# A change to a kernel

A Trainium2 kernel in raw Bass. Each change is traced through the code before it is run; then its result is given, and at the end why.

## The inputs

From the reference program:

~~~python
D_MODEL = 1024
BATCH = 1
SEQ = 256
DEPTH = 2
HEAD_DIM = 64
N_FOX = 6
N_DSA = 5
N_SB = 5
N_IDX_HEADS = 8
IDX_DIM = 64
TOPK_MAX = 256
N_MEM = 256
N_CA_HEADS = 4
CA_HEAD_DIM = 128
D_FF = 2816
ROPE_THETA = 10000.0
Q_BLOCK = 128
NORM_EPS = 1e-6
N_BRANCH = 3
HALF_STEP = 0.5
FGATE_BIAS_OFFSET = 3.0
FOX_W = N_FOX * HEAD_DIM
DSA_W = N_DSA * HEAD_DIM
SB_W = N_SB * HEAD_DIM
CA_W = N_CA_HEADS * CA_HEAD_DIM
IN_SPLITS = (3 * FOX_W, N_FOX, 3 * DSA_W, N_IDX_HEADS * IDX_DIM, IDX_DIM, N_IDX_HEADS, 3 * SB_W, N_BRANCH * D_MODEL)
D_IN = 3 * FOX_W + N_FOX + 3 * DSA_W + N_IDX_HEADS * IDX_DIM + IDX_DIM + N_IDX_HEADS + 3 * SB_W + N_BRANCH * D_MODEL
MIX_WIDTH = D_MODEL
SSD_HEADS = 8
SSD_HEAD_DIM = 64
SSD_INNER = SSD_HEADS * SSD_HEAD_DIM
SSD_GROUPS = 2
SSD_STATE = 128
SSD_CONV = 4
SSD_CHUNK = 256
SSD_XBC = SSD_INNER + 2 * SSD_GROUPS * SSD_STATE
SC_HEADS = 4
SC_HEAD_DIM = 64
SC_WIDTH = SC_HEADS * SC_HEAD_DIM
SC_CONV = 3
NSA_HEADS = 4
NSA_HEAD_DIM = 64
def setup_inputs(seed=0):
    out = dict(first_inputs(seed))
    for name, value in second_inputs(seed + 1).items():
        if name != "x":
            out[name + "_2"] = value
    return out
def setup_inputs(seed=0):
    import zlib
    import numpy as np
    out = dict(_drawn_inputs(seed))
    spreads = {}
    factors = {'ca_norm': 6.855,
     'mem_norm': 6.093,
     'ssd_d_2': 5.052,
     'ssd_norm_w_2': 3.205,
     'cmp_k_pos_2': 64.0,
     'cmp_v_pos_2': 28.475,
     'ffn_norm_w_2': 3.147,
     'ffn_conv_b_2': 3.199,
     'final_norm_w_2': 8.691,
     'ffn2_norm': 3.374}
    for name, (base, spread) in spreads.items():
        noise = np.random.default_rng([zlib.crc32(name.encode()), seed]).standard_normal(out[name].shape)
        drawn = base * np.exp(spread * noise) if base else spread * noise
        out[name] = jnp.asarray(drawn.astype(out[name].dtype))
    for name, factor in factors.items():
        out[name] = (out[name] * factor).astype(out[name].dtype)
    return out
~~~

## The kernel

This version passes the check below. Parts that the changes do not touch are left out, as marked.

~~~python
import numpy as np
import concourse.bass as bass
from concourse import mybir
from contextlib import ExitStack
F32 = mybir.dt.float32
I32 = mybir.dt.int32
ALU = mybir.AluOpType
ACT = mybir.ActivationFunctionType
AX = mybir.AxisListType
P = 128
D = 1024
S = 256
T = S // P
C = D // P
DEPTH = 2
HD = 64
N_FOX, N_DSA, N_SB, N_IDX = 6, 5, 5, 8
FOX_W, DSA_W, SB_W = N_FOX * HD, N_DSA * HD, N_SB * HD
CA_H, CA_W = 4, 512
# ... lines 20 to 27 left out
O_FQ, O_FK, O_FV = 0, FOX_W, 2 * FOX_W
# ... lines 29 to 38 left out
Z_Z, Z_X = 0, SSD_W
# ... lines 40 to 47 left out
N_CMP = (S - CMP_BLOCK) // CMP_STRIDE + 1
def constants():
    i = np.arange(P)
    inc = (i[:, None] <= i[None, :]).astype(np.float32)
    rot = np.zeros((P, P), np.float32)
# ... lines 53 to 94 left out
class Banks:
# ... lines 96 to 105 left out
    def released(self, name="dve_released"):
        return self.n.value(name) + sum(p == name for p in self.pending)
def build(nc, io, out, plan, found):
    const_at, _ = constants()
    n_const = sum(w for _, w in const_at.values())
    ctx = ExitStack()
    with ctx:
# ... lines 113 to 122 left out
        rope = sb("rope", [P, 2, 2, S])
# ... lines 124 to 134 left out
        a4 = sb("a4", [P, 4, S])
# ... lines 136 to 139 left out
        bank = [ctx.enter_context(nc.psum_tensor(f"bank{i}", [P, 512], F32)) for i in range(8)]
        def K(name, a=0, b=None):
            o, w = const_at[name]
            return consts[:, o + a:o + (w if b is None else b)]
# ... lines 144 to 170 left out
        hsT = cw(C, S)
# ... lines 172 to 176 left out
        V_F, V_FF, V_D = 0, FOX_W, FOX_W + N_FOX
# ... lines 178 to 180 left out
        oT = ca(C, S)
        xr = ca(2, S)
        ca = Carve(arena)
        cqT, ckT, cv, coT = ca(CA_H, S), ca(CA_H, S), ca(T, CA_W), ca(CA_H, S)
# ... lines 185 to 189 left out
        yT = ca(C, S)
        pcT = ca(NSA_H, S)
        xr2 = ca(2, S)
# ... lines 193 to 196 left out
        mT0 = g3[:, 0:C * S]
# ... lines 198 to 205 left out
        lf, lfn, lf2, lf3, cq = (cs_(T, 8) for _ in range(5))
# ... lines 207 to 211 left out
        sem = {name: ctx.enter_context(nc.semaphore(name)) for name in (
            [f"weights_in{r}" for r in range(RING)]
            + ["ident_in", "x_in0", "x_in1", "consts_in",
# ... lines 215 to 219 left out
               "proj_done",
# ... lines 221 to 230 left out
               "sums_ready",
               "mean_summed",
# ... lines 233 to 238 stand in the diff
               "mem_squared", "mem_rstd_done", "mem_scaled", "mem_ready", "memg_ready",
               "softplus_in", "softplus_out",
# ... lines 241 to 248 left out
        def seen(engine, kind):
            i = seen_at.get((engine, kind), 0)
            seen_at[engine, kind] = i + 1
            return bank[where[kind][i]]
        UP1 = ([("fq", i, O_FQ + P * i, P) for i in range(3)] + [("fk", i, O_FK + P * i, P) for i in range(3)]
# ... lines 254 to 259 left out
        ROPED = ("iq", "ik", "dq", "dk")
        TOK1 = [[(O_FV, 256, V_F)],
# ... lines 262 to 264 left out
        UP2 = ([("z", i, Z_Z + P * i, P) for i in range(4)] + [("xbc", i, Z_X + P * i, P) for i in range(8)]
               + [("sc", i, Z_SC + P * i, P) for i in range(6)] + [("nq", i, Z_Q + P * i, P) for i in range(2)]
               + [("kv", 0, Z_KC, P), ("ks", 0, Z_KS, -HD), ("kw", 0, Z_KW, -HD)])
# ... lines 268 to 276 left out
        def tile_parts(tiles):
            parts = []
            for j, (_, _, o, w) in enumerate(tiles):
                parts += [(j * P, o, -w), (j * P - w, o, -w)] if w < 0 else [(j * P, o, w)]
            return parts
        def tok_parts(cols):
            parts, a = [], 0
            for o, w, _ in cols:
                parts.append((a, o, w))
# ... lines 286 to 290 left out
        class Loader:
            def __init__(self, sp, n):
                self.sp, self.n, self.g, self.used = sp, n, 0, [None] * RING
            def slot(self, used_by):
                last = self.used.pop(0)
                self.used.append(used_by)
# ... lines 297 to 320 left out
            def ffn(self, w_gu, w_down, l, ff):
                for f in range(-(-ff // P)):
                    width = min(P, ff - f * P)
# ... lines 324 to 326 left out
        def _(sp):
# ... lines 328 to 330 left out
            xr_ = io["x"][0].rearrange("(t p) d -> p t d", p=P)
# ... lines 332 to 397 left out
        def _(pe):
            n = Counts()
            banks = Banks(n, where)
            slots = Slots(n)
            def free(kind, releaser="dve_released"):
                last = banks.oldest()
                if last:
                    pe.wait_ge(sem[last[0]], last[1])
                return bank[banks.take(kind, releaser)]
# ... lines 407 to 415 left out
            def tok(b, t, view, width, src):
                for c in range(C):
                    mm = pe.matmul(b[:, 0:width], src[:, c, t * P:(t + 1) * P], view[:, c, 0:width],
                                   start=(c == 0), stop=(c == C - 1))
# ... lines 420 to 435 left out
            def down(src, chunks, ready, last_rows=P):
# ... lines 437 to 449 left out
                for s in range(tail):
                    view = load(s)
                    for k in (2 * s, 2 * s + 1):
                        pe.wait_ge(*ready(k))
                        for m in range(C):
# ... lines 455 to 464 left out
            def ffn(ff, between=None, gated=True):
                n_f = -(-ff // P)
                base = banks.released("gu_ready")
                for f in range(n_f):
                    width = min(P, ff - f * P)
# ... lines 470 to 474 left out
                    for half in range(2):
                        b = free("up_done", "gu_ready" if gated and half else "dve_released")
                        up(b, view, half * P, width, xg if 2 * f < EARLY else hT, first=(f == 0 and half == 0))\
                            .then_inc(sem["up_done"], 1)
                        norm_step(2 * f + half)
                    if between:
                        between(f)
# ... lines 482 to 490 stand in the diff
                    pe.wait_ge(*loaded)
                    for j, (name, _, _, width) in enumerate(tiles):
                        w = P if width < 0 else width
                        k = 2 * i + j
                        if k == EARLY:
                            h_known()
# ... lines 497 to 516 stand in the diff
                pe.wait_ge(*loaded)
                for t in range(T):
                    b = free(kind, releaser)
                    tok(b, t, view, width, src).then_inc(sem[kind], 1)
            def gate_tiles(count):
                for _ in range(count // 2):
# ... lines 523 to 525 left out
                    for j in range(2):
                        b = free("gate_done", "act_released")
                        up(b, view, j * P, P, hT).then_inc(sem["gate_done"], 1)
            def turn(p, h_n):
                for h in range(h_n):
                    b = free("pt_done", "act_released")
# ... lines 532 to 534 left out
            def weigh(b, p0, v, pt, start=True, stop=True):
                pe.matmul(b[p0:p0 + HD, 0:S], v[0], pt[:, 0:S], start=start, stop=False, skip_group_check=True)
                return pe.matmul(b[p0:p0 + HD, P:S], v[1], pt[:, S:TRI], start=False, stop=stop, skip_group_check=True)
            def mem_turn(f):
                if f == 14:
                    pe.wait_ge(sem["mem_scaled"], n("mem_scaled"))
                    for k in range(4):
                        b = free("attn_done")
# ... lines 543 to 546 left out
                        mm.then_inc(sem["attn_done"], 1)
                if f in (16, 18):
                    l = (f - 16) // 2
                    pe.wait_ge(sem["rows2_in"], 16 * VEC2_DMAS * DEPTH)
                    b = free("attn_done")
                    for g in range(4):
                        mm = pe.transpose(b[:, g * P:(g + 1) * P], rows2[:, l, g, :], ident)
                    mm.then_inc(sem["attn_done"], 1)
            def attention1():
                pe.wait_ge(sem["dve_released"], banks.released())
                for h in range(N_SB):
                    b = free("attn_done")
# ... lines 559 to 561 left out
                      .then_inc(sem["attn_done"], 1)
                gate_tiles(6)
                pe.wait_ge(sem["operand_ready"], n("operand_ready"))
                for h in range(N_SB):
                    b = free("attn_done")
                    pe.matmul(b[:, 0:S], K("after"), LS[:, h, 0:S], start=True, stop=False, skip_group_check=True)
                    pe.matmul(b[:, P:S], ones, LS[:, h, S:TRI], start=False, stop=True, skip_group_check=True)
                    pe.matmul(b[:, S:TRI], K("after"), LS[:, h, S:TRI], start=True, stop=True)\
                      .then_inc(sem["attn_done"], 1)
                pe.wait_ge(sem["operand_ready"], n("operand_ready"))
                b = free("attn_done")
                pe.matmul(b[:, 0:8], incl, lf[:, 0, :], start=True, stop=True)
                pe.matmul(b[:, 8:16], ones, lf[:, 0, :], start=True, stop=False)
                pe.matmul(b[:, 8:16], incl, lf[:, 1, :], start=False, stop=True).then_inc(sem["attn_done"], 1)
                gate_tiles(4)
                pe.wait_ge(sem["operand_ready"], n("operand_ready"))
                for i in range(3):
                    b = free("attn_done")
                    for h in range(2 * i, min(2 * i + 2, N_SB)):
                        p0 = HD if h == 4 else HD * (h % 2)
                        v = [vtok[:, t, V_S + HD * h:V_S + HD * (h + 1)] for t in range(T)]
                        mm = weigh(b, p0, v, zS[:, h, :])
                    mm.then_inc(sem["attn_done"], 1)
# ... lines 585 to 597 left out
                        mm.then_inc(sem["attn_done"], 1)
# ... lines 599 to 605 left out
                        mm.then_inc(sem["attn_done"], 1)
# ... lines 607 to 609 left out
                pe.wait_ge(sem["act_released"], banks.released("act_released"))
# ... lines 611 to 615 left out
                    mm.then_inc(sem["attn_done"], 1)
# ... lines 617 to 623 left out
                        mm.then_inc(sem["attn_done"], 1)
# ... lines 625 to 627 left out
                pe.wait_ge(sem["act_released"], banks.released("act_released"))
# ... lines 629 to 633 left out
                    mm.then_inc(sem["attn_done"], 1)
                pe.wait_ge(sem["dve_released"], banks.released())
                for m in range(C):
                    if m % 2 == 0:
                        view, loaded = slots.next(10)
                        view = view.rearrange("p (m k n) -> p m k n", m=2, k=C)
                        pe.wait_ge(*loaded)
                    w = view[:, m % 2, :, :]
                    for own, tail in (((0, 1, 2), None), ((3, 4), 0), ((5, 6), HD)):
                        b = free("proj_done")
# ... lines 644 to 649 left out
                        mm.then_inc(sem["proj_done"], 1)
                merged = n.value("operand_ready")
                down(hsT, C, lambda k: (sem["operand_ready"], merged + k + 1))
                n("operand_ready", C)
            def memory():
                pe.wait_ge(sem["memg_ready"], n("memg_ready"))
                for j in range(2):
# ... lines 657 to 659 left out
                    for i in range(2):
                        b = free("proj_done")
                        up(b, view, i * P, P, memG).then_inc(sem["proj_done"], 1)
# ... lines 663 to 665 left out
                for j in range(2):
# ... lines 667 to 669 left out
                    for i in range(2):
                        b = free("proj_done")
                        up(b, view, i * P, P, hT).then_inc(sem["proj_done"], 1)
                pe.wait_ge(sem["dve_released"], banks.released())
                for t in range(T):
                    for i in range(2):
                        b = free("attn_done")
# ... lines 677 to 680 left out
                        mm.then_inc(sem["attn_done"], 1)
# ... lines 682 to 684 left out
                for h in range(CA_H):
                    b = free("pt_done", "act_released")
# ... lines 687 to 691 left out
                pe.wait_ge(sem["act_released"], banks.released("act_released"))
                for h in range(CA_H):
                    b = free("attn_done")
                    for k in range(T):
                        mm = pe.matmul(b[:, 0:S], cv[:, k, h * P:(h + 1) * P], cpT[:, h, k * S:(k + 1) * S],
                                       start=(k == 0), stop=(k == T - 1))
                    mm.then_inc(sem["attn_done"], 1)
# ... lines 699 to 705 stand in the diff
                for half in range(2):
                    view, loaded = slots.next(2)
                    view = view.rearrange("p (j n) -> p j n", n=P)
                    pe.wait_ge(*loaded)
                    for b, p0 in ((bk, 0), (bv, HD)):
                        for j in range(16):
                            mm = pe.matmul(b[:, 0:N_CMP], view[p0:p0 + HD, j, :],
                                           cmpX[p0:p0 + HD, 16 * half + j, :],
# ... lines 714 to 716 left out
                for t in range(T):
                    b = free("attn_done")
                    for i in range(4):
                        mm = pe.transpose(b[:, i * P:(i + 1) * P], xbc[:, i, t * P:(t + 1) * P], ident)
                    mm.then_inc(sem["attn_done"], 1)
                for g in range(2):
                    b = free("attn_done")
                    pe.matmul(b[:, 0:S], xbc[:, 4 + g, 0:P], xbc[:, 6 + g, :], start=True, stop=True)
                    pe.matmul(b[:, S:TRI], xbc[:, 4 + g, P:S], xbc[:, 6 + g, P:S], start=True, stop=True)\
                      .then_inc(sem["attn_done"], 1)
                b = free("attn_done")
                pe.matmul(b[:, 0:8], incl, lf[:, 0, :], start=True, stop=True)
                pe.matmul(b[:, 8:16], ones, lf[:, 0, :], start=True, stop=False)
                pe.matmul(b[:, 8:16], incl, lf[:, 1, :], start=False, stop=True).then_inc(sem["attn_done"], 1)
                for h in range(SSD_H):
                    b = free("attn_done")
                    pe.matmul(b[:, 0:S], lf[:, 0, h:h + 1].to_broadcast([P, P]), K("upto"), start=True, stop=False,
                              skip_group_check=True)
                    pe.matmul(b[:, P:S], lf[:, 1, h:h + 1].to_broadcast([P, P]), incl, start=False, stop=True,
                              skip_group_check=True).then_inc(sem["attn_done"], 1)
                pe.wait_ge(sem["operand_ready"], n("operand_ready"))
                b = free("attn_done")
                pe.matmul(b[:, 0:N_CMP], w2s[:, layer[0], 0:P], hid[:, 0, 0:N_CMP], start=True, stop=True)
                pe.matmul(b[0:N_CMP, 16:16 + HD], hid[:, 1, 0:N_CMP], w2s[:, layer[0], P:P + HD],
                          start=True, stop=True).then_inc(sem["attn_done"], 1)
                pe.wait_ge(sem["dve_released"], banks.released())
                for g in sharing(NSA_H):
                    b = free("attn_done")
# ... lines 745 to 749 left out
                    mm.then_inc(sem["attn_done"], 1)
                for t in range(T):
                    w = P * (t + 1)
                    for kT in (ksT, kwT):
                        for g in sharing(NSA_H):
                            b = free("attn_done")
# ... lines 756 to 758 left out
                            mm.then_inc(sem["attn_done"], 1)
                pe.wait_ge(sem["operand_ready"], n("operand_ready"))
                for i in range(SSD_H // 2):
                    b = free("attn_done")
# ... lines 763 to 765 left out
                    mm.then_inc(sem["attn_done"], 1)
                pe.wait_ge(sem["operand_ready"], n("operand_ready"))
                b = free("attn_done")
# ... lines 769 to 772 left out
                mm.then_inc(sem["attn_done"], 1)
                pe.wait_ge(sem["operand_ready"], n("operand_ready"))
                for t in range(T):
                    b = free("pt_done", "act_released")
# ... lines 777 to 780 left out
                pe.wait_ge(sem["act_released"], banks.released("act_released"))
                for i in range(NSA_H // 2):
                    b = free("attn_done")
                    for h in (2 * i, 2 * i + 1):
                        p0 = HD * (h % 2)
                        pe.matmul(b[p0:p0 + HD, 0:S], vcs[0:N_CMP, :], pcT[0:N_CMP, h, :], start=True, stop=False,
# ... lines 787 to 789 left out
                        weigh(b, p0, vs, npT[:, h, :], start=False, stop=False)
                        mm = weigh(b, p0, vw, npT[:, NSA_H + h, :], start=False, stop=True)
                    mm.then_inc(sem["attn_done"], 1)
                pe.wait_ge(sem["rstd_done"], n("rstd_done"))
                b = free("attn_done")
# ... lines 795 to 797 left out
                mm.then_inc(sem["attn_done"], 1)
                parts = n.value("operand_ready")
                down(yT, C, lambda k: (sem["operand_ready"], parts + 1))
# ... lines 801 to 804 left out
            b = free("attn_done")
            pe.transpose(b[:, 0:P], rows1[:, :], ident).then_inc(sem["attn_done"], 1)
# ... lines 807 to 811 left out
                        mm = pe.transpose(acc(m)[:, t * P:(t + 1) * P], x_in[:, t, m * P:(m + 1) * P], ident)
                mm.then_inc(sem["acc_done"], 1)
            for l in range(DEPTH):
# ... lines 815 to 821 stand in the diff
                memory()
                ffn(D_FF)
# ... lines 824 to 830 stand in the diff
                ffn(D_FF2, gated=False)
            for half in range(2):
                for k in range(2):
                    pe.wait_ge(sem["xg_ready"], n("xg_ready"))
                for t in range(T):
                    b = free("attn_done")
                    for j in range(4):
                        mm = pe.transpose(b[:, j * P:(j + 1) * P], xT[:, 4 * half + j, t * P:(t + 1) * P], ident)
                    mm.then_inc(sem["attn_done"], 1)
            norm_step(0)
        @block.scalar
        def _(act):
            n = Counts()
            def load(dst, src, name):
                act.dma_start(dst, src).then_inc(sem[name], 16)
# ... lines 846 to 855 left out
            def exps(*parts):
                act.wait_ge(sem["exp_in"], n("exp_in"))
                for v in parts:
                    ins = act.activation(v, v, ACT.Exp)
                ins.then_inc(sem["exp_out"], 1)
            def sigmoids(*parts):
                act.wait_ge(sem["sigmoid_in"], n("sigmoid_in"))
# ... lines 863 to 868 stand in the diff
                act.drain()
                act.activation(v, v, ACT.Exp, scale=-1.0)
                act.drain()
                act.activation(v, v, ACT.Ln, bias=1.0).then_inc(sem["softplus_out"], 1)
            def turned(dst, h_n, w):
                for h in range(h_n):
                    act.wait_ge(sem["pt_done"], n("pt_done"))
                    act.activation(dst[:, h, 0:w], seen("act", "pt_done")[:, 0:w], ACT.Copy)\
                       .then_inc(sem["act_released"], 1)
            def ffn1(between=None):
                for f in range(22):
                    j = f % 4
                    if 2 * f < EARLY:
                        act.wait_ge(sem["gate_ready"], n("gate_ready"))
                        act.activation(e4[:, j, :], a4[:, j, :], ACT.Sigmoid).then_inc(sem["gate_sigmoid"], 1)
# ... lines 884 to 893 left out
            def ffn2():
                for f in range(22):
                    w = min(P, D_FF2 - f * P)
                    act.wait_ge(sem["gate_ready"], n("gate_ready"))
                    act.activation(e4[0:w, f % 4, :], a4[0:w, f % 4, :], ACT.Sigmoid).then_inc(sem["gate_sigmoid"], 1)
# ... lines 899 to 942 left out
            for l in range(DEPTH):
                ffn1(start_work if l == 0 else None)
                if l == 0:
                    act.wait_ge(sem["sin_in"], n("sin_in"))
# ... lines 947 to 952 stand in the diff
                exps(zS[:, :, :])
                gate_tiles(6, 6)
                for t in range(T):
                    exps(sc[:, t, 0:N_FOX, 0:P * (t + 1)])
                gate_tiles(12, 6)
                turned(pT, N_FOX, TRI)
                gate_tiles(18, 2)
                for t in range(T):
# ... lines 961 to 966 stand in the diff
                    ins = act.activation(memG[:, c, :], memN[:, c, :], ACT.Copy, scale=gain("mem", l, c))
                ins.then_inc(sem["memg_ready"], 1)
                norm()
                for t in range(T):
                    exps(csc[:, t, :, :])
                for j in range(2):
                    for t in range(T):
                        act.wait_ge(sem["gate_done"], n("gate_done"))
                        act.activation(cv[:, t, 2 * P * j:2 * P * (j + 1)], seen("act", "gate_done")[:, 0:2 * P],
                                       ACT.Copy).then_inc(sem["act_released"], 1)
                turned(cpT, CA_H, T * S)
                norm()
                ffn1()
# ... lines 980 to 985 stand in the diff
                sigmoids((hidE[:, :, :], 2.0 * float(np.sqrt(2.0 / np.pi))))
                exps(mT[:, :, :])
# ... lines 988 to 990 left out
                for t in range(T):
                    act.wait_ge(sem["pt_done"], n("pt_done"))
                    act.activation(pcT[0:N_CMP, :, t * P:(t + 1) * P],
                                   seen("act", "pt_done")[0:N_CMP, :].rearrange("p (h q) -> p h q", q=P), ACT.Copy)\
# ... lines 995 to 1002 left out
        def _(pool):
            n = Counts()
            def power(dst, src, w, done="rstd_done"):
                pool.wait_ge(sem["ms_done"], n("ms_done"))
                pool.tensor_tensor(dst, src, nhalf[:, 0:1].to_broadcast([P, w]), ALU.pow).then_inc(sem[done], 1)
# ... lines 1008 to 1017 left out
            for _ in range(4 * DEPTH):
                power(rstd[:, :], ms[:, :], 2)
            power(rstd[:, :], ms[:, :], 2)
            for _ in range(3 * DEPTH):
                power(rstd[:, :], ms[:, :], 2)
        @block.vector
        def _(v):
# ... lines 1025 to 1029 left out
            def tt(out_, a, b, op):
                return v.tensor_tensor(out_, a, b, op)
# ... lines 1032 to 1037 left out
            def boundary(kind, gained, scale=1.0):
# ... lines 1039 to 1043 left out
                for k in range(4):
                    xs = xT[:, 2 * k:2 * k + 2, :]
                    b = bank[4 + k][:, :].rearrange("p (c s) -> p c s", s=S)
                    if kind == "norm":
                        ins = tt(xs, xg[:, 2 * k:2 * k + 2, :], spread(2), ALU.mult)
                    else:
                        v.wait_ge(sem["acc_done"], n("acc_done"))
                        if kind == "turned":
                            ins = v.tensor_copy(xs, b)
                        else:
                            ins = stt(xs, b, scale, xs, ALU.mult, ALU.add)
                    ins.then_inc(sem["x_ready"], 1)
# ... lines 1056 to 1115 left out
            def start_work(f):
# ... lines 1117 to 1119 left out
                if f == 9:
                    v.wait_ge(sem["mem_rstd_done"], n("mem_rstd_done"))
                    for t in range(T):
                        ins = ts(mem_rows[:, t, :], mem_rows[:, t, :], mem_rstd[:, t:t + 1], None, ALU.mult)
                    ins.then_inc(sem["mem_scaled"], 1)
                if f == 14:
                    for k in range(4):
                        v.wait_ge(sem["attn_done"], n("attn_done"))
                        ins = v.tensor_copy(memN[:, 2 * k:2 * k + 2, :],
                                            seen("dve", "attn_done")[:, :].rearrange("p (c s) -> p c s", s=S))
                        ins.then_inc(sem["dve_released"], 1)
                    v.drain().then_inc(sem["mem_ready"], 1)
                if f in (16, 18):
                    l, a = (f - 16) // 2, 0
                    v.wait_ge(sem["attn_done"], n("attn_done"))
                    b = seen("dve", "attn_done")
                    for g, k in enumerate((66, 88, 88, CMP_BLOCK)):
                        ins = v.tensor_copy(vecs2[:, l, a:a + k], b[:, g * P:g * P + k])
                        a += k
                    ins.then_inc(sem["dve_released"], 1)
                    v.drain()
            def ffn1(between=None):
                normed()
                for f in range(22):
                    j = f % 4
                    if 2 * f < EARLY:
                        v.wait_ge(sem["up_done"], n("up_done"))
                        tt(a4[:, j, :], seen("dve", "up_done")[:, 0:S], rbc[:, :], ALU.mult)\
                            .then_inc(sem["dve_released"], 1)
# ... lines 1149 to 1152 left out
                        tt(a4[:, j, :], a4[:, j, :], e4[:, j, :], ALU.mult)
                        v.drain()
                        tt(guT[:, f, :], a4[:, j, :], b4[:, j, :], ALU.mult).then_inc(sem["gu_ready"], 1)
                    else:
                        v.wait_ge(sem["gate_sigmoid"], n("gate_sigmoid"))
                        v.wait_ge(sem["up_done"], n("up_done", 2))
                        tt(a4[:, j, :], e4[:, j, :], seen("dve", "up_done")[:, 0:S], ALU.mult)\
                            .then_inc(sem["dve_released"], 1)
                        v.drain()
                        tt(guT[:, f, :], a4[:, j, :], seen("dve", "up_done")[:, 0:S], ALU.mult)\
# ... lines 1163 to 1167 left out
            def conv_ffn(dst, b, w, l, f, half):
# ... lines 1169 to 1171 left out
                ts(dst, b[0:w, 0:S], vec(2), vec(3), ALU.mult, ALU.add)
                v.drain()
                stt(dst[:, 1:S], b[0:w, 0:S - 1], vec(1), dst[:, 1:S], ALU.mult, ALU.add)
                v.drain()
                return stt(dst[:, 2:S], b[0:w, 0:S - 2], vec(0), dst[:, 2:S], ALU.mult, ALU.add)
            def ffn2(l):
                normed()
                for f in range(22):
                    j, w = f % 4, min(P, D_FF2 - f * P)
                    a_, b_ = a4[0:w, j, :], b4[0:w, j, :]
                    for half, dst in ((0, a_), (1, b_)):
                        v.wait_ge(sem["up_done"], n("up_done"))
                        b = seen("dve", "up_done")
                        if 2 * f < EARLY:
                            tt(topw[:, half, :], b[:, 0:S], rbc[:, :], ALU.mult).then_inc(sem["dve_released"], 1)
                            v.drain()
                            conv_ffn(dst, topw[:, half, :], w, l, f, half)
                        else:
                            conv_ffn(dst, b, w, l, f, half).then_inc(sem["dve_released"], 1)
                        if half == 0:
                            v.drain().then_inc(sem["gate_ready"], 1)
                    v.drain()
                    v.wait_ge(sem["gate_sigmoid"], n("gate_sigmoid"))
                    tt(a_, a_, e4[0:w, j, :], ALU.mult)
# ... lines 1196 to 1209 stand in the diff
                        v.drain()
# ... lines 1211 to 1230 stand in the diff
                tt(p, p, m.unsqueeze(2).to_broadcast([P, h_n, w]), ALU.subtract).then_inc(sem["exp_in"], 1)
            def softmax_b(p, m, h_n, w):
                v.tensor_reduce(m, p, axis=AX.X, op=ALU.add)
# ... lines 1234 to 1237 left out
            def outputs(dst, count, last_rows=(0, P)):
                for i in range(count):
                    v.wait_ge(sem["attn_done"], n("attn_done"))
                    b = seen("dve", "attn_done")
                    p0, p1 = last_rows if i == count - 1 else (0, P)
                    d = dst(i)
                    v.tensor_copy(d[p0:p1, :], b[p0:p1, 0:S]).then_inc(sem["dve_released"], 1)
            def place1(name, i, w, b, early):
                dst = DEST1[name][0:w, i, :]
                scale = HD ** -0.5 if name in ("fq", "sq") else 1.0
                if early:
                    ins = stt(dst, b[0:w, 0:S], scale, rbc[0:w, :], ALU.mult, ALU.mult)
                else:
                    ins = ts(dst, b[0:w, 0:S], scale, None, ALU.mult)
                ins.then_inc(sem["dve_released"], 1)
            def mixer1(l):
                normed()
                proj(UP1, {k: DEST1[k] for k in ROPED}, place1, 0, xr)
                for cols in TOK1:
                    for t in range(T):
                        v.wait_ge(sem["proj_done"], n("proj_done"))
                        b = seen("dve", "proj_done")
                        a = 0
                        for _, w, c in cols:
                            ins = v.tensor_copy(vtok[:, t, c:c + w], b[:, a:a + w])
                            a += w
                        ins.then_inc(sem["dve_released"], 1)
                v.drain()
                for h in range(N_SB):
                    v.wait_ge(sem["attn_done"], n("attn_done"))
# ... lines 1268 to 1283 left out
                strict = K("strict_t").unsqueeze(1).to_broadcast([P, N_SB, TRI])
# ... lines 1285 to 1290 left out
                    v.wait_ge(sem["attn_done"], n("attn_done"))
                    tt(zS[:, h, :], seen("dve", "attn_done")[:, 0:TRI], lbS[:, h, :], ALU.add)\
                        .then_inc(sem["dve_released"], 1)
                v.drain().then_inc(sem["exp_in"], 1)
                v.wait_ge(sem["attn_done"], n("attn_done"))
                v.tensor_copy(cq[:, :, :], seen("dve", "attn_done")[:, 0:16].rearrange("p (t h) -> p t h", h=8))\
                 .then_inc(sem["dve_released"], 1)
# ... lines 1298 to 1300 left out
                for t in range(T):
                    w = P * (t + 1)
                    for g in sharing(N_FOX):
                        v.wait_ge(sem["attn_done"], n("attn_done"))
                        b = seen("dve", "attn_done")
                        for j, h in enumerate(g):
                            ins = stt(sc[:, t, h, 0:w], b[:, j * S:j * S + w], cq[:, t, h:h + 1],
                                      K("causal", P * (1 - t), 2 * P), ALU.add, ALU.add)
                        ins.then_inc(sem["dve_released"], 1)
# ... lines 1310 to 1314 left out
                        v.wait_ge(sem["attn_done"], n("attn_done"))
# ... lines 1316 to 1318 left out
                            .then_inc(sem["dve_released"], 1)
# ... lines 1320 to 1349 left out
                        v.wait_ge(sem["attn_done"], n("attn_done"))
# ... lines 1351 to 1354 left out
                            .then_inc(sem["dve_released"], 1)
# ... lines 1356 to 1369 left out
                for m in range(C):
                    for k in range(3):
                        v.wait_ge(sem["proj_done"], n("proj_done"))
                        tt(a4[:, k, :], gates[:, C * k + m, :], seen("dve", "proj_done")[:, 0:S], ALU.mult)\
                            .then_inc(sem["dve_released"], 1)
# ... lines 1375 to 1377 left out
                    tt(hsT[:, m, :], a4[:, 0, :], a4[:, 2, :], ALU.add).then_inc(sem["operand_ready"], 1)
                    v.drain()
            def memory():
                normed()
                for h in range(CA_H):
                    v.wait_ge(sem["proj_done"], n("proj_done"))
                    v.tensor_copy(ckT[:, h, :], seen("dve", "proj_done")[:, 0:S]).then_inc(sem["dve_released"], 1)
                for h in range(CA_H):
                    v.wait_ge(sem["proj_done"], n("proj_done"))
                    v.tensor_copy(cqT[:, h, :], seen("dve", "proj_done")[:, 0:S]).then_inc(sem["dve_released"], 1)
                for t in range(T):
                    for i in range(2):
                        v.wait_ge(sem["attn_done"], n("attn_done"))
                        ts(csc[:, t, 2 * i:2 * i + 2, :], seen("dve", "attn_done")[:, :].rearrange("p (h k) -> p h k", h=2),
                           P ** -0.5, None, ALU.mult).then_inc(sem["dve_released"], 1)
# ... lines 1393 to 1403 left out
            def place2(l):
                taps = lambda a: vecs2[:, l, a:a + 1]
                def place(name, i, w, b, early):
                    if name == "z":
                        tt(zT[:, i, :], b[:, 0:S], rbc[:, :], ALU.mult)
                        tt(zE[:, i, :], b[:, 0:S], rbc[:, :], ALU.mult).then_inc(sem["dve_released"], 1)
                    elif name == "xbc":
                        d = xbc[:, i, :]
                        ts(d, b[:, 0:S], taps(40 + i), taps(48 + i), ALU.mult, ALU.add)
                        for back in (1, 2, 3):
                            v.drain()
                            ins = stt(d[:, back:S], b[:, 0:S - back], taps(40 + i - 8 * back), d[:, back:S],
                                      ALU.mult, ALU.add)
                        ins.then_inc(sem["dve_released"], 1)
                    elif i < 4:
                        v.tensor_copy(scm[:, i, :], b[:, 0:S]).then_inc(sem["dve_released"], 1)
                    else:
                        tt(scm[:, i, :], b[:, 0:S], scm[:, i - 2, :], ALU.mult).then_inc(sem["dve_released"], 1)
                return place
            def mixer2(l):
# ... lines 1424 to 1426 left out
                for t in range(T):
                    v.wait_ge(sem["proj_done"], n("proj_done"))
                    v.tensor_copy(vtok2[:, t, :], seen("dve", "proj_done")[:, 0:148]).then_inc(sem["dve_released"], 1)
# ... lines 1430 to 1478 left out
                    v.wait_ge(sem["attn_done"], n("attn_done"))
                    tt(xdt[:, t, :].rearrange("p (h d) -> p h d", d=HD),
                       seen("dve", "attn_done")[:, :].rearrange("p (h d) -> p h d", d=HD),
                       lfn[:, t, :].unsqueeze(2).to_broadcast([P, SSD_H, HD]), ALU.mult).then_inc(sem["dve_released"], 1)
                for g in range(2):
                    v.wait_ge(sem["attn_done"], n("attn_done"))
                    v.tensor_copy(cbT[:, g, :], seen("dve", "attn_done")[:, 0:TRI]).then_inc(sem["dve_released"], 1)
                v.wait_ge(sem["attn_done"], n("attn_done"))
                v.tensor_copy(cq[:, :, :], seen("dve", "attn_done")[:, 0:16].rearrange("p (t h) -> p t h", h=8))\
                 .then_inc(sem["dve_released"], 1)
                v.drain()
                for h in range(SSD_H):
                    v.wait_ge(sem["attn_done"], n("attn_done"))
# ... lines 1492 to 1494 left out
                        .then_inc(sem["dve_released"], 1)
                v.drain().then_inc(sem["exp_in"], 1)
                v.wait_ge(sem["attn_done"], n("attn_done"))
                b = seen("dve", "attn_done")
                v.tensor_copy(kcT[:, 0:N_CMP], b[:, 0:N_CMP])
                v.tensor_copy(vcs[0:N_CMP, :], b[0:N_CMP, 16:16 + HD]).then_inc(sem["dve_released"], 1)
                for g in sharing(NSA_H):
                    v.wait_ge(sem["attn_done"], n("attn_done"))
                    b = seen("dve", "attn_done")[:, 0:NSA_H * 16].rearrange("p (t h n) -> p t h n", t=T, h=2)
                    for t in range(T):
                        ins = stt(cmpS[:, t, of(g), 0:N_CMP], b[:, t, :, 0:N_CMP], HD ** -0.5,
                                  K("cmpneg", 16 * t, 16 * t + N_CMP).unsqueeze(1).to_broadcast([P, 2, N_CMP]),
                                  ALU.mult, ALU.add)
                    ins.then_inc(sem["dve_released"], 1)
# ... lines 1509 to 1512 left out
                            v.wait_ge(sem["attn_done"], n("attn_done"))
# ... lines 1514 to 1516 left out
                                .then_inc(sem["dve_released"], 1)
# ... lines 1518 to 1530 left out
                    v.wait_ge(sem["attn_done"], n("attn_done"))
                    stt(yT[:, i, :], xbc[:, i, :], bcast[:, b0 + 16 + i:b0 + 17 + i], seen("dve", "attn_done")[:, 0:S],
                        ALU.mult, ALU.add).then_inc(sem["dve_released"], 1)
# ... lines 1534 to 1554 left out
                v.wait_ge(sem["attn_done"], n("attn_done"))
                ts(ms[:, :], seen("dve", "attn_done")[:, 0:T], 1.0 / SSD_W, EPS, ALU.mult, ALU.add)\
                    .then_inc(sem["dve_released"], 1)
# ... lines 1558 to 1573 left out
                v.wait_ge(sem["attn_done"], n("attn_done"))
# ... lines 1575 to 1580 left out
            v.wait_ge(sem["attn_done"], n("attn_done"))
# ... lines 1582 to 1610 left out
                    v.wait_ge(sem["attn_done"], n("attn_done"))
# ... lines 1612 to 1619 left out
def kernel(**inputs):
# ... lines 1621 to 1627 left out
    for _ in range(2):
        nc = _bacc.Bacc("TRN2", target_bir_lowering=False, num_devices=1)
        io = {k[3:]: nc.dram_tensor(k, a.shape, _mybir.dt.from_np(a.dtype), kind="ExternalInput").ap()
# ... lines 1631 to 1637 left out
~~~

## The check

Each version is built for the chip and then run in the instruction-level simulator with its race detector on. The run must end, and the outputs must be finite and agree with the reference within bounds. A version can fail by a data race, a semaphore race, a deadlock, NaN or inf, wrong values, a read of memory that it has not written, or a refusal by the build. The simulator fills memory that was never written with NaN and refuses most reads of bytes that still belong to an earlier tile. The race detector takes semaphore waits and drains, with what follows from them, as order. Queue order serves between TensorE's matmuls and transposes, except in the row-tile case below; on another engine it does not order a compute instruction's write after an earlier compute instruction's read, whatever the distance. It also counts as data races, when nothing orders them, two engines on one PSUM bank and 32-partition quadrant, reads included; two matmuls from different row tiles of one tiling mode into one bank and quadrant; and two Pool instructions in which different Q7 cores both read or both write the same 16 partitions, the cores being counted from each operand's start partition. A wait on an engine's compute instruction covers its earlier compute instructions. Most reads of SBUF or PSUM bytes last written under another tensor's name are refused, padding included.

## Change 1, to the kernel above

~~~diff
--- before.py
+++ after.py
@@ -233,6 +233,7 @@
                "ms_done",
                "rstd_done",
                "rstd_spread",
+               "halves_turned", "turned_used",
                "h_ready",
                "gate_sigmoid",
                "gate_ready",
@@ -482,9 +483,7 @@
                 down(guT, n_f, lambda k: (sem["gu_ready"], base + k + 1), ff - (n_f - 1) * P)
                 if not gated:
                     n("gu_ready", n_f)
-            def proj(tiles_all, roped):
-                late = []
-                tile = 0
+            def proj(tiles_all):
                 for i, tiles in enumerate(pairs(tiles_all)):
                     view, loaded = slots.next(len(tile_parts(tiles)))
                     view = view.rearrange("p (c n) -> p c n", n=S)
@@ -497,20 +496,6 @@
                         b = free("proj_done")
                         up(b, view, j * P, w, xg if k < EARLY else hT, first=(k == 0)).then_inc(sem["proj_done"], 1)
                         norm_step(k)
-                        copied = banks.released()
-                        while late:
-                            rotate(*late.pop(0))
-                        if name in roped:
-                            late.append((tile % 2, copied))
-                            tile += 1
-                while late:
-                    rotate(*late.pop(0))
-            def rotate(buf, copied):
-                pe.wait_ge(sem["dve_released"], copied)
-                b = free("attn_done")
-                pe.matmul(b[:, 0:S], K("rot"), rope_src[0][:, buf, :], start=True, stop=True)\
-                  .then_inc(sem["attn_done"], 1)
-            rope_src = [xr]
             def tokens(loads, width, src, kind="proj_done", releaser="dve_released"):
                 view, loaded = slots.next(loads)
                 view = view.rearrange("p (c n) -> p c n", n=S)
@@ -699,7 +684,7 @@
                 weighed = banks.released() - CA_H
                 down(coT, CA_H, lambda k: (sem["dve_released"], weighed + k + 1))
             def mixer2():
-                proj(UP2, ("nq", "kv", "ks", "kw"))
+                proj(UP2)
                 tokens(len(TOK2), 148, hT)
                 pe.wait_ge(sem["operand_ready"], n("operand_ready"))
                 bk, bv = free("cmp_tile"), free("cmp_tile")
@@ -815,7 +800,7 @@
                 ffn(D_FF, mem_turn if l == 0 else None)
                 if l == 0:
                     pe.wait_ge(sem["consts_in"], 16)
-                proj(UP1, ROPED)
+                proj(UP1)
                 for cols in TOK1:
                     tokens(len(cols), sum(w for _, w, _ in cols), hT)
                 attention1()
@@ -824,7 +809,6 @@
             n("xg_ready", 4)
             norm_step(0)
             norm_step(1)
-            rope_src[0] = xr2
             for l in range(DEPTH):
                 layer[0] = l
                 mixer2()
@@ -863,6 +847,22 @@
                 for v, s in parts:
                     ins = act.activation(v, v, ACT.Sigmoid, scale=s)
                 ins.then_inc(sem["sigmoid_out"], 1)
+            def turn_halves(tiles_all, roped, xr_):
+                tile = 0
+                for name, _, _, width in tiles_all:
+                    done = n("proj_done")
+                    b = seen("act", "proj_done")
+                    if name in roped:
+                        w = HD if name == "kv" else P if width < 0 else width
+                        act.wait_ge(sem["proj_done"], done)
+                        if tile >= 2:
+                            act.wait_ge(sem["turned_used"], n("turned_used"))
+                        for p0 in range(0, w, HD):
+                            act.activation(xr_[p0:p0 + 32, tile % 2, :], b[p0 + 32:p0 + HD, 0:S], ACT.Copy, scale=-1.0)
+                            ins = act.activation(xr_[p0 + 32:p0 + HD, tile % 2, :], b[p0:p0 + 32, 0:S], ACT.Copy)
+                        ins.then_inc(sem["halves_turned"], 1)
+                        tile += 1
+                n("turned_used", 2)
             def softplus(v, src):
                 act.wait_ge(sem["softplus_in"], n("softplus_in"))
                 act.activation(v, src, ACT.Abs)
@@ -947,6 +947,10 @@
                     act.activation(rope[:, :, :, :].rearrange("p a b c -> p (a b c)"),
                                    arena[:, 0:4 * S], ACT.Sin).then_inc(sem["sin_out"], 1)
                 norm()
+                turn_halves(UP1, ROPED, xr)
+                n("proj_done", T * len(TOK1))
+                for _ in range(T * len(TOK1)):
+                    seen("act", "proj_done")
                 softplus(lS[:, :, :], zS[:, :, :])
                 softplus(lf3[:, :, :], lf3[:, :, :])
                 gate_tiles(0, 6)
@@ -961,6 +965,9 @@
                     exps(sc[:, t, 0:N_DSA, 0:P * (t + 1)])
                 gate_tiles(20, 4)
                 turned(pT, N_DSA, TRI)
+                n("proj_done", 3 * C + 2 * CA_H)
+                for _ in range(3 * C + 2 * CA_H):
+                    seen("act", "proj_done")
                 if l == 0:
                     act.wait_ge(sem["mem_ready"], n("mem_ready"))
                 for c in range(C):
@@ -980,6 +987,10 @@
                 norm()
             norm()
             for l in range(DEPTH):
+                turn_halves(UP2, ("nq", "kv", "ks", "kw"), xr2)
+                n("proj_done", T)
+                for _ in range(T):
+                    seen("act", "proj_done")
                 sigmoids((mT0[:, :], 1.0), (zE[:, :, :], 1.0), (g12[:, :, :], 1.0))
                 softplus(lf3[:, :, :], lf3[:, :, :])
                 exps(anegs[:, :])
@@ -1196,14 +1207,7 @@
                     v.drain()
                     tt(guT[0:w, f, :], a_, b_, ALU.mult).then_inc(sem["gu_ready"], 1)
             def proj(tiles_all, roped, place, blk, xr_):
-                late, tile = [], 0
-                def combine(dst, buf, w):
-                    v.wait_ge(sem["attn_done"], n("attn_done"))
-                    tt(a4[0:w, 0, :], xr_[0:w, buf, :], rope[0:w, blk, 0, :], ALU.mult)
-                    tt(a4[0:w, 1, :], seen("dve", "attn_done")[0:w, 0:S], rope[0:w, blk, 1, :], ALU.mult)
-                    v.drain()
-                    tt(dst, a4[0:w, 0, :], a4[0:w, 1, :], ALU.add).then_inc(sem["dve_released"], 1)
-                    v.drain()
+                tile = 0
                 for k, (name, i, _, width) in enumerate(tiles_all):
                     w = P if width < 0 else width
                     if name == "sc" and i >= 4:
@@ -1211,20 +1215,19 @@
                     v.wait_ge(sem["proj_done"], n("proj_done"))
                     b = seen("dve", "proj_done")
                     if name in roped:
+                        v.wait_ge(sem["halves_turned"], n("halves_turned"))
                         if name == "kv":
                             v.tensor_copy(kvT[HD:P, 0, :], b[HD:P, 0:S])
-                        v.tensor_copy(xr_[0:w, tile % 2, :], b[0:w, 0:S]).then_inc(sem["dve_released"], 1)
+                            w = HD
+                        tt(a4[0:w, 0, :], b[0:w, 0:S], rope[0:w, blk, 0, :], ALU.mult).then_inc(sem["dve_released"], 1)
+                        tt(a4[0:w, 1, :], xr_[0:w, tile % 2, :], rope[0:w, blk, 1, :], ALU.mult)\
+                            .then_inc(sem["turned_used"], 1)
+                        v.drain()
+                        tt(roped[name][0:w, i, :], a4[0:w, 0, :], a4[0:w, 1, :], ALU.add)
+                        v.drain()
+                        tile += 1
                     else:
                         place(name, i, w, b, k < EARLY)
-                    while late:
-                        combine(*late.pop(0))
-                    if name in roped:
-                        if name == "kv":
-                            w = HD
-                        late.append((roped[name][0:w, i, :], tile % 2, w))
-                        tile += 1
-                while late:
-                    combine(*late.pop(0))
             def softmax_a(p, m, h_n, w):
                 v.tensor_reduce(m, p, axis=AX.X, op=ALU.max)
                 v.drain()
~~~

### Trace

1. Hunks in order.
- Semaphore list: adds `halves_turned` and `turned_used`.
- PE `proj`: drops `roped`, `late`, `tile`.
- PE: removes `rotate`, its wait on `dve_released`, its `free("attn_done")` bank, the `K("rot")` matmul and `rope_src`.
- PE calls: `proj(UP2)`, `proj(UP1)`; `rope_src[0] = xr2` goes.
- ACT: new `turn_halves` reads `proj_done` banks, writes `xr_[.., tile % 2, :]`, waits on `proj_done` and `turned_used`, increments `halves_turned`.
- ACT layer 1: `turn_halves(UP1, ROPED, xr)`, then skips `T * len(TOK1)` and `3 * C + 2 * CA_H` counts.
- ACT layer 2: `turn_halves(UP2, ..., xr2)`, then skips `T`.
- DVE `proj`: `combine` goes; roped tiles wait on `halves_turned`, read `b` and `xr_`, write `a4[:, 0:2]` and the destination, increment `dve_released` and `turned_used`.

2. Removed rotation and bank counts. Per roped tile PE loses one `attn_done` increment and one bank whose releaser is `dve_released`. DVE loses one `n("attn_done")`, one `seen("dve", "attn_done")` and one `dve_released` increment in `combine`. One `dve_released` per projection bank remains, now on the first `tt`. Both sides drop equally. The removed `pe.wait_ge(sem["dve_released"], copied)` guarded only PE's read of `xr`, which no longer exists.

3. Does ACT's `proj_done` count follow PE's? PE per layer in part one: `len(UP1)` in `proj`, `T` per TOK1 entry in `tokens`, C × 3 = 24 in the merge loop, 2×2 + 2×2 = 8 in `memory`. ACT takes `len(UP1)`, `T * len(TOK1)`, and 24 + 8 = 32. The `cv` tiles are received under `gate_done`. Part two: 4+8+6+2+3 = 23 tiles plus T = 2 on PE; ACT takes 23 plus 2. `seen` is keyed by (engine, kind), and ACT advances it once per count. Aligned for both layers.

4. `turned_used` counts. UP2 has 5 roped tiles: nq0, nq1, kv, ks, kw. Layer 0: tiles 0, 1 do not wait; tiles 2, 3, 4 wait for 1, 2, 3; `n("turned_used", 2)` brings the count to 5. DVE posts 5. Layer 1 waits for 6, 7, 8 and ends at 10. Wait value 1 is DVE's read of `xr2[:, 0]` for tile 0, the buffer that tile 2 overwrites. The same arithmetic holds for any roped count of at least 2 in UP1, whose list is partly left out. Each new semaphore has one incrementing engine, so every wait value names one instruction.

5. Two engines on one bank? The Trainium skill, "PSUM — Partial Sum Buffer", states that a ScalarE read and a VectorE read on one bank and quadrant collide. DVE's reads of a roped `b`, the kv copy `b[HD:P]` included, follow `v.wait_ge(sem["halves_turned"], ...)`, posted by ACT's last copy; a wait on an engine's compute instruction covers its earlier compute instructions. ACT touches no unroped bank. PE reuses the bank after `dve_released`, on `tt(a4[0:w, 0, :], b...)`, which follows the same wait and covers the kv copy. The chain ACT → DVE → PE closes it.

6. Deadlock? ACT tile k needs PE's tile and DVE's tile k−2; DVE tile k needs ACT tile k; PE needs DVE's release of the oldest bank. All point backwards. ACT's earlier work (`norm()`, the Sin) precedes `turn_halves` and its later work (`softplus`) is fed by DVE after `proj` in layer one. In part two, `sigmoid_in` is posted in left-out lines 1424–1478; `zE` is written inside `proj`, and nothing printed in DVE's `proj` waits on `sigmoid_out`. No printed cycle.

7. Operand legality and values. ACT reads PSUM and writes fp32 SBUF, 32 partitions, starts 0/32/64/96: p0 = 0 gives out 0:32 from 32:64 negated and out 32:64 from 0:32; p0 = 64 gives 64:96 from 96:128 and 96:128 from 64:96. That is (−x2, x1) per 64-wide head. The Trainium skill does not say that input and output starts must match for an ACTIVATE. The filling of `rot` is left out, so the sign cannot be compared from printed lines. DVE's new `tt` has one PSUM input; the second has two SBUF inputs, both from partition 0. The old code also copied roped tiles without `rbc`; UP2's roped tiles are k = 18..22.

8. Written before read? For kv ACT writes `xr2[0:64]` and DVE sets `w = HD` before reading. For ks, kw (width −64) both use P. For other widths both use `width`. `xr` and `xr2` are read only where ACT just wrote them under that name.

9. `a4` on DVE. Each roped tile: two writes, `v.drain()`, add, `v.drain()`. The next tile's writes follow the last drain. First roped tile of UP2: earlier `a4` users lie in `ffn2`/`ffn1`, and the xbc placements drain three times in between. In UP1 the unprinted `normed()` and `boundary` stand between; the old `combine` wrote `a4` at nearly that point with no extra drain. ACT's reads of `a4` in the FFN were waited for through `gate_sigmoid`. The kv destination appears to be `kvT[0:64]`, disjoint from the copy into `kvT[HD:P]`.

10. The writer of `xr`/`xr2` moves from DVE to ACT, and tiles 0, 1 have no `turned_used` wait. Both are carved from `arena`, shared with `cqT` and other buffers of other phases. What orders ACT's write after earlier users? ACT waits on `proj_done` for this tile. PE reached it after `down(guT, ...)`, which waited on the last `gu_ready`, and for k < EARLY after DVE's boundary output; for k ≥ EARLY after `h_known()`. So PE's earlier reads and DVE's work up to the boundary and norm are covered, including the previous layer's reads of `xr`. ACT's own Sin read of `arena[:, 0:4 * S]` posts `sin_out`, and `norm()` follows, a round trip through other engines; its lines and the carve offsets are left out. Within `proj`, DVE writes other carve names of the same phase, distinct from `xr`.

11. Timing of `rope`. DVE read `rope` in `combine` inside `proj` before; it now reads one tile earlier. The new `halves_turned` wait covers ACT's earlier Sin that writes `rope`, so this read is ordered outright.

12. Weighing. No printed line gives a certain fault: counts match on all four semaphores, and each bank passes PE → ACT → DVE → PE through waits. Remaining possible faults are a refusal of the partition-shifted ACT copy, a sign mismatch with the unseen `rot`, and an arena overlap for ACT's first `xr` write. The riskiest new access is DVE's read of a bank that ACT also reads, closed by `v.wait_ge(sem["halves_turned"], n("halves_turned"))`. The version is forecast to pass.

Verdict before the run: it passes the check (chance of passing: 72 in 100).

### Result

The version passed the check. It also gave the right result on a Trainium2 chip.

## Why change 1 passed

A near version failed with a data race:

~~~text
PsumBankConflict: PSUM bank conflict (core 0): Activation READ(bank1) and the earlier DVE READ(bank1) both use PSUM bank 1, partitions 32-63, and nothing orders them: the earlier instruction is DVE instruction #146 and engine Activation is only synchronized with DVE instructions through #142.
Prior Instruction I-9693 : DVE TensorTensor wait:S[proj_done]>=7 out=[dt.float32@a4_set:[[1024, 128], [1, 256]]] in=[dt.float32@bank1_set:[[512, 128], [1, 256]], dt.float32@rope_set:[[1024, 128], [1, 256]]] op=AluOpType.mult 
[cut]
~~~

From that version to this one:

~~~diff
--- before.py
+++ after.py
@@ -1216,10 +1216,9 @@
                     b = seen("dve", "proj_done")
                     if name in roped:
+                        v.wait_ge(sem["halves_turned"], n("halves_turned"))
                         if name == "kv":
                             v.tensor_copy(kvT[HD:P, 0, :], b[HD:P, 0:S])
                             w = HD
-                        tt(a4[0:w, 0, :], b[0:w, 0:S], rope[0:w, blk, 0, :], ALU.mult)
-                        v.wait_ge(sem["halves_turned"], n("halves_turned"))
-                        v.drain().then_inc(sem["dve_released"], 1)
+                        tt(a4[0:w, 0, :], b[0:w, 0:S], rope[0:w, blk, 0, :], ALU.mult).then_inc(sem["dve_released"], 1)
                         tt(a4[0:w, 1, :], xr_[0:w, tile % 2, :], rope[0:w, blk, 1, :], ALU.mult)\
                             .then_inc(sem["turned_used"], 1)
~~~

The change makes ScalarE a second reader of each roped projection bank: `turn_halves` copies `b[p0 + 32:p0 + HD, 0:S]` and `b[p0:p0 + 32, 0:S]`, and DVE reads the same `b`. The Trainium skill, "PSUM — Partial Sum Buffer", states that two engines on one bank and 32-partition quadrant collide on trn2, reads against reads included; colliding readers mostly get wrong data. The check's message applies the same rule.

The line that keeps it right is `v.wait_ge(sem["halves_turned"], n("halves_turned"))`, placed first under `if name in roped:`. ACT posts `halves_turned` on its last copy, so DVE's kv copy and `tt(a4[0:w, 0, :], b[0:w, 0:S], ...)` both follow ACT's reads. The `dve_released` increment on that `tt` then returns the bank to PE after both readers.

In the near version that `tt` stood before the wait. The message names it: I-9693, a DVE TensorTensor into `a4` from `bank1` and `rope`, waiting only on `proj_done` >= 7. ACT waits on the same `proj_done` count, so nothing orders the two reads and they may overlap. Partitions 32-63 are the source of ACT's first copy at `p0 = 0`. Before the change no such wait was needed, since DVE alone read these banks.

The trace in hindsight. Step 5 decided it: it named the shared bank and the `halves_turned` wait, the line whose later placement failed in the near version. Step 4 gives false wait values for UP2: ACT's `n` and `turned_used` have already counted the roped tiles of UP1 in both layers, so value 1 is the first roped tile of UP1 and UP2's waits lie higher by that total; the differences it gives hold, so its conclusion stands. Several steps rested on left-out lines: step 6 on where `sigmoid_in` is posted, step 7 on the filling of `rot`, step 9 on `normed()`, `boundary` and the kv destination, step 10 on the carve offsets and `norm()`. The pass, with the right result on the chip, settles the partition-shifted ACT copy and the sign against `rot`. The silent race detector settles the arena doubt about ACT's first `xr` write, for the simulator's ordering rules.

To carry over. When a change adds a second engine as reader of a PSUM bank and 32-partition quadrant, check that every read of that bank and quadrant by one engine, the first included, follows a wait that covers the other engine's last read of it. A wait by both on the producer's semaphore does not order them.
